# A change to a kernel

A Trainium2 kernel in raw Bass. Each change is traced through the code before it is run; then its result is given, and at the end why.

## The inputs

From the reference program:

~~~python
D_MODEL = 1024
BATCH = 1
SEQ = 2048
DEPTH = 1
MIX_W = 256
N_BRANCH = 4
CONV_A = 3
SC_HEADS = 4
POOL_WINDOWS = (2, 4, 8, 16)
POOL_GROUPS = len(POOL_WINDOWS)
POOL_GC = MIX_W // POOL_GROUPS
S5_GROUP_CH = 16
S5_GROUPS = MIX_W // S5_GROUP_CH
S5_STATE = 64
S5_EIG_CLIP = -1e-4
LRU_HEADS = 4
LRU_HD = MIX_W // LRU_HEADS
LRU_CONV = 4
LRU_C = 8.0
COLS_A = 3 * MIX_W
COLS_B = MIX_W
COLS_C = MIX_W
COLS_D = 2 * MIX_W
IN_COLS = COLS_A + COLS_B + COLS_C + COLS_D
N_GROUPS = 4
EXP_PER_GROUP = 8
N_EXPERTS = N_GROUPS * EXP_PER_GROUP
TOP_K = 2
D_EXPERT = 512
MOE_BLOCK = 128
EPS = 1e-6
kernel_name = "hybrid_gated_conv_pool_s5_rglru_hmoe"
~~~

The reference program's inputs, by name, type and shape:

~~~text
x: float32 [1, 2048, 1024]
norm1_g: float32 [1, 1024]
w_in: float32 [1, 1024, 1792]
conv_a_w: float32 [1, 3, 256]
pool_w: float32 [1, 4, 64, 64]
pool_b: float32 [1, 4, 64]
pool_scale: float32 [1, 256]
s5_lambda_re: float32 [1, 16, 64]
s5_lambda_im: float32 [1, 16, 64]
s5_log_step: float32 [1, 16]
s5_b_re: float32 [1, 16, 64, 16]
s5_b_im: float32 [1, 16, 64, 16]
s5_c_re: float32 [1, 16, 16, 64]
s5_c_im: float32 [1, 16, 16, 64]
s5_d: float32 [1, 256]
s5_glu_w: float32 [1, 256, 256]
s5_glu_b: float32 [1, 256]
lru_conv_w: float32 [1, 4, 256]
lru_conv_b: float32 [1, 256]
lru_wa: float32 [1, 4, 64, 64]
lru_ba: float32 [1, 4, 64]
lru_wx: float32 [1, 4, 64, 64]
lru_bx: float32 [1, 4, 64]
lru_lambda: float32 [1, 256]
merge_gate_w: float32 [1, 1024, 4096]
merge_gate_b: float32 [1, 4096]
branch_w: float32 [1, 4, 256, 1024]
w_out: float32 [1, 1024, 1024]
norm2_g: float32 [1, 1024]
router_group_w: float32 [1, 1024, 4]
router_group_b: float32 [1, 4]
router_expert_w: float32 [1, 1024, 32]
router_expert_b: float32 [1, 32]
expert_w1: float32 [1, 32, 1024, 512]
expert_w3: float32 [1, 32, 1024, 512]
expert_w2: float32 [1, 32, 512, 1024]
final_norm_g: float32 [1024]
~~~

## The kernel

This version passes the check below. Parts that the changes do not touch are left out, as marked.

~~~python
import math
from contextlib import ExitStack
import concourse.bass as bass
from concourse import mybir
F32 = mybir.dt.float32
F32R = mybir.dt.float32r
I32 = mybir.dt.int32
U32 = mybir.dt.uint32
ALU = mybir.AluOpType
ACT = mybir.ActivationFunctionType
AX = mybir.AxisListType
ds = bass.ds
P = 128
T = 2048
D = 1024
KD = D // P
# ... lines 17 to 19 left out
NBR = 4
G, EPG = 4, 8
E = G * EPG
DE = 512
FE = DE // P
R = G + E
HB = P // 2
PARTS = 5
BOTH, HIGH, LOW = slice(0, P), slice(HB, HB + P), slice(HB + P, HB + 2 * P)
NSTEP = (T - P) // HB
NB = 94
# ... lines 31 to 34 left out
class Ring:
# ... lines 36 to 39 left out
    def bank(self, use):
# ... lines 41 to 43 left out
class Steps:
    def __init__(self, eng, sem, per=0):
        self.eng, self.sem, self.per, self.n, self.base = eng, sem, per, 0, 0
# ... lines 47 to 51 left out
    def settle(self):
        self.eng.wait_ge(self.sem, self.base + self.n)
# ... lines 54 to 76 left out
def mix_branches(nc, io, dram, held_sems):
    CT = 512
    CH = T // CT
# ... lines 80 to 85 left out
    with ExitStack() as ctx:
        def sb(name, shape, dt=F32):
            return ctx.enter_context(nc.sbuf_tensor(name, shape, dt))
        def sem(name):
            held_sems.append(nc.alloc_semaphore(name))
            return held_sems[-1]
        ps = [ctx.enter_context(nc.psum_tensor(f"mixps{i}", [P, CT], F32)) for i in range(8)]
# ... lines 93 to 102 left out
        gr = Ring(sem("act_tile_full"), sem("act_tile_free"), ps[0:2], g_uses)
        br = Ring(sem("dve_tile_full"), sem("dve_tile_free"), ps[2:4], b_uses)
# ... lines 105 to 108 left out
        ident = sb("ident", [P, P])
# ... lines 110 to 133 left out
        xT = sb("xT", [P, KD, CT])
# ... lines 135 to 167 left out
        y_full, y_free, y_pre, y_sq, y_u, y_t, yg_full, glu_t = (sem("y_full"), sem("y_free"), sem("y_pre"), sem("y_sq"),
# ... lines 169 to 214 left out
        def _(sp):
# ... lines 216 to 219 left out
            def load_x(first):
                for t in range(TC):
                    sp.dma_start(xin[:, t], io["x"][0, ds(first + t * P, P), :]).then_inc(x_in[t], 16)
            def store_xT(first):
                sp.dma_start(dram["xT"][:, :, ds(first, CT)].rearrange("k p t -> p k t"), xT[:]).then_inc(xT_out, 16)
# ... lines 225 to 228 left out
            sp.dma_start(g1[:], io["norm1_g"][0].rearrange("(k p) -> p k", p=P), allow_slow_non_contiguous=True).then_inc(g1_in, 16)
            for dst, src in angle_params:
                sp.dma_start(dst, src, allow_slow_non_contiguous=True).then_inc(angle_in, 16)
            for i in range(len(FIRST_F)):
                load_win(i)
            for dst, src in params:
                sp.dma_start(dst, src, allow_slow_non_contiguous=True).then_inc(par_in, 16)
            sp.wait_ge(bd_zero, 1)
            for i, nm in enumerate(("pool_w", "lru_wa", "lru_wx")):
                for g in range(4):
                    q = 64 * (g % 2)
                    sp.dma_start(bd[q:q + 64, i, g // 2, q:q + 64], io[nm][0, g]).then_inc(bd_in, 16)
# ... lines 241 to 249 left out
            def trip(c, last):
                gb, bb = held(sp, c * GPER + PRE), held(sp, c * BPER)
                c8 = held(sp, c * 8)
                ahead, nxt = held(sp, ((c + 2) % CH) * CT), held(sp, c * CT + CT)
# ... lines 254 to 270 left out
                for i, b in enumerate((1, 3, 0, 2)):
                    sp.wait_ge(ys_full, c8 + 2 * i + 2)
                    sp.sem_inc(passed, 1)
                    sp.dma_start(dram["ys"][b, :, :, ds(c * CT, CT)].rearrange("j p t -> p j t"), ys[:, b]).then_inc(ys_out[b], 16)
# ... lines 275 to 283 left out
        def _(pool):
            pool.memset(bd[:], 0.0).then_inc(bd_zero, 1)
            pool.memset(ident[:], 0.0).then_inc(idz, 1)
# ... lines 287 to 308 left out
        def _(act):
# ... lines 310 to 315 left out
            def scale_rows(c):
                act.wait_ge(rst_set, c + 1)
                for t in range(TC):
                    act.activation(xin[:, t], xin[:, t], ACT.Copy, scale=rst[:, t:t + 1]).then_inc(xh_full, 1)
            def copy_xT(c, base):
                act.wait_ge(xT_out, c * 16 + 16)
                for k in range(KD):
                    act.wait_ge(gr.full, base + k + 1)
                    act.activation(xT[:, k], gr.bank(("t", k))[:], ACT.Copy, scale=g1[:, k:k + 1]).then_inc(gr.free, 1)
            def evac_first(c):
                for f in FIRST_F:
                    act.wait_ge(gr.full, first_turn(c, f))
                    act.activation(DST[f], gr.bank(("f", f))[:], ACT.Copy).then_inc(gr.free, 1)
# ... lines 329 to 338 left out
            for i in range(2):
                for u in range(2):
                    act.activation(BT[i][:, u], ps[4 + i][:, u * P:(u + 1) * P], ACT.Copy).then_inc(pre_a, 1)
                    act.activation(CTr[i][:, u], ps[6 + i][:, u * P:(u + 1) * P], ACT.Copy,
                                   scale=(1.0 if i == 0 else -1.0)).then_inc(pre_a, 1)
            def trip(c, last):
                gb, c8 = held(act, c * GPER + PRE), held(act, c * 8)
                def evac(dst, f):
                    act.wait_ge(gr.full, gb + gr.turn(("f", f)))
                    act.activation(dst, gr.bank(("f", f))[:], ACT.Copy).then_inc(gr.free, 1)
                for n, f in enumerate(SLOT_F):
                    if f in (4, 5):
                        continue
                    if f in (12, 13):
                        act.wait_ge(gr.full, gb + gr.turn(("f", f)))
                        act.activation(lq[:, f - 12], gr.bank(("f", f))[:], ACT.Square).then_inc(lru_a, 1)
# ... lines 355 to 368 left out
                    if n == 5:
                        for j in range(2):
                            act.wait_ge(gl_u, c * 2 + j + 1)
                            act.activation(lq[:, j], lq[:, j], ACT.Tanh, scale=GELU_S).then_inc(gl_t, 1)
                    if n == 7:
                        for j in range(2):
                            act.wait_ge(lru_q, c * 2 + j + 1)
                            act.activation(lru[:, j, 3], lru[:, j, 3], ACT.Sqrt, scale=-0.25).then_inc(lru_m, 1)
# ... lines 377 to 385 left out
                for j in range(2):
                    act.wait_ge(y_u, c * 2 + j + 1)
                    act.activation(yq[:, j], yq[:, j], ACT.Tanh, scale=GELU_S).then_inc(y_t, 1)
# ... lines 389 to 402 left out
        def _(pe):
# ... lines 404 to 411 left out
            def turn_x(c, base):
                pe.wait_ge(xh_full, c * TC + TC)
                for k in range(KD):
                    pe.wait_ge(gr.free, base + k + 1)
                    for t in range(TC):
                        last = pe.transpose(gr.bank(("t", k))[:, t * P:(t + 1) * P], xin[:, t, k * P:(k + 1) * P], ident[:])
                    last.then_inc(gr.full, 1)
# ... lines 419 to 434 left out
            def trip(c, last_trip):
                gb, bb, sb_ = held(pe, c * GPER + PRE), held(pe, c * BPER), held(pe, c * NS)
                pe.wait_ge(gr.free, first_turn(c, 9) + 2)
                for n, f in enumerate(SLOT_F):
# ... lines 439 to 447 left out
                    if n == 3:
                        for j in range(2):
                            pe.wait_ge(xc_full, c * 2 + j + 1)
                            for i, nm in enumerate(("r", "i")):
                                pe.wait_ge(gr.free, gb + gr.turn((nm, j)))
                                pe.matmul(gr.bank((nm, j))[:], bd[:, 1 + i, j], xc[:, j], start=True, stop=True).then_inc(gr.full, 1)
                    if n == 7:
                        for j in range(2):
                            pe.wait_ge(pooled, c * 2 + j + 1)
                            pe.wait_ge(br.free, bb + br.turn(("pool", j)))
                            pe.matmul(br.bank(("pool", j))[:], bd[:, 0, j], ys[:, 1, j], start=True, stop=True).then_inc(br.full, 1)
                    if 2 <= n < NS + 2:
                        s = n - 2
                        u, q = s // 4, 32 * (s % 4)
                        if s % 4 == 0:
                            pe.wait_ge(y_free, c * 2 + u + 1)
# ... lines 464 to 481 left out
        def _(dve):
# ... lines 483 to 486 left out
            dve.sem_inc(y_free, 1)
# ... lines 488 to 535 left out
            dve.tensor_copy(tcos[:, :, 0:1], pt(CO).unsqueeze(2)).then_inc(unit_rot, 1)
            dve.tensor_copy(tsin[:, :, 0:1], pt(ST).unsqueeze(2)).then_inc(unit_rot, 1)
# ... lines 538 to 600 left out
            def trip(c, last):
# ... lines 602 to 684 left out
                def conv_a(j):
                    stood(2 + j)
                    dve.wait_ge(br.full, bb + br.turn(("f", 4 + j)))
                    dve.tensor_tensor(va[:, j, 2:2 + CT], br.bank(("f", 4 + j))[:], bgcg[:, 2 + j], ALU.mult).then_inc(br.free, 1)
# ... lines 689 to 698 left out
                def y_in(u):
                    dve.wait_ge(y_full, cs + 4 * u + 4)
                    dve.scalar_tensor_tensor(yg[:, u], su[:, u], vec[:, SD, u:u + 1], yps[:], ALU.mult, ALU.add).then_inc(y_free, 1)
                    dve.wait_ge(y_free, c2 + u + 2)
# ... lines 703 to 743 left out
            with dve.Fori(0, CH - 1) as c:
                trip(c, False)
            trip(CH - 1, True)
def merge_branches(nc, io, dram, logits, done_sems):
    TM = 512
    TRIPS = T // TM
# ... lines 750 to 755 left out
    PIECE = 4
    PIECES = (KD + 2 * NBR) // PIECE
    SU = NBR
    assert PIECES == MT == 4
    with ExitStack() as ctx:
        def sb(name, shape, dt=F32):
            return ctx.enter_context(nc.sbuf_tensor(name, shape, dt))
        def sem(name):
            return ctx.enter_context(nc.semaphore(name))
        ps = [ctx.enter_context(nc.psum_tensor(f"mrgps{i}", [P, 512], F32)) for i in range(5)]
        act_hi, act_lo = sb("act_hi", [P, KD + 2 * NBR, TM], F32R), sb("act_lo", [P, KD + 2 * NBR, TM], F32R)
        act_raw = sb("act_raw", [P, 2, PIECE * TM])
        merged = sb("merged", [P, KD, TM])
        wout = sb("wout", [P, KD, D])
        w_raw = sb("w_raw", [P, NBR, WK, P])
        w_hi, w_lo = sb("w_hi", [P, 2, WK, P], F32R), sb("w_lo", [P, 2, WK, P], F32R)
        gt, tmp = sb("gt", [P, TM]), sb("tmp", [P, TM])
        xr, xn = sb("xr", [P, 2, D]), sb("xn", [P, 2, D])
        xnT = sb("xnT", [P, KD, P])
        sqj = sb("sqj", [P, D])
        g2 = sb("g2", [P, D])
        rw = sb("rw", [P, KD, R])
        rb = sb("rb", [P, R])
# ... lines 779 to 784 stand in the diff
        r_full, r_free = sem("router_full"), sem("router_free")
        par_in, idz, idn = sem("m_params_in"), sem("m_ident_zero"), sem("m_ident")
        w_in, w_hi_set, w_split = [sem(f"mw_in{k}") for k in range(NBR)], sem("w_hi_set"), sem("w_split")
        act_in, act_hi_set, act_split = [sem(f"acts_in{i}") for i in range(2)], sem("act_hi_set"), sem("act_split")
        wout_in = sem("wout_in")
        x_in, h_out, n_out = ([sem(f"{n}{i}") for i in range(2)] for n in ("xr_in", "h_out", "n_out"))
        h_done, sq_done, n_full = sem("h_done"), sem("h_squared"), sem("xn_full")
        half_b, dstep, passed = sem("half_bias"), sem("m_dve_step"), sem("m_passed")
        nc.clear_and_free_semaphores(done_sems)
        block = ctx.enter_context(nc.Block())
        params = ((mb[:], io["merge_gate_b"][0].rearrange("(k d p) -> p k d", k=NBR, p=P)),
                  (g2[:], io["norm2_g"][0:1].partition_broadcast(P)),
                  (rw[:, :, 0:G], io["router_group_w"][0].rearrange("(k p) n -> p k n", p=P)),
                  (rw[:, :, G:R], io["router_expert_w"][0].rearrange("(k p) n -> p k n", p=P)),
                  (rb[:, 0:G], io["router_group_b"][0:1].partition_broadcast(P)),
                  (rb[:, G:R], io["router_expert_b"][0:1].partition_broadcast(P)))
        @block.sync
        def _(sp):
            def load_piece(m, c):
                cols = ds(m * TM, TM)
                if c < PIECES // 2:
                    src = dram["xT"][PIECE * c:PIECE * (c + 1), :, cols].rearrange("k p t -> p k t")
                else:
                    b = 2 * (c - PIECES // 2)
                    src = dram["ys"][b:b + 2, :, :, cols].rearrange("b j p t -> p (b j) t")
                sp.dma_start(act_raw[:, c % 2].rearrange("p (k t) -> p k t", t=TM), src).then_inc(act_in[c % 2], 16)
            def load_weights(k, d):
                sp.dma_start(w_raw[:, k, 0:KD], io["merge_gate_w"][0, :, ds(k * D + d * P, P)].rearrange("(k p) n -> p k n", p=P))\
                  .then_inc(w_in[k], 16)
                sp.dma_start(w_raw[:, k, KD:WK], io["branch_w"][0, k, :, ds(d * P, P)].rearrange("(k p) n -> p k n", p=P))\
# ... lines 815 to 823 left out
            for dst, src in params:
                sp.dma_start(dst, src, allow_slow_non_contiguous=True).then_inc(par_in, 16)
            sp.dma_start(wout[:], io["w_out"][0].rearrange("(k p) n -> p k n", p=P)).then_inc(wout_in, 16)
# ... lines 827 to 829 left out
            with sp.Fori(0, TRIPS) as m:
                with sp.Fori(0, KD) as d:
                    for k in range(NBR):
                        sp.wait_ge(w_split, (m * KD + d) * SU + (k + 1))
                        load_weights(k, (d + 1) % KD)
                m8 = sp.snap(m * MT)
                def load_x(t):
                    sp.wait_ge(h_out[t % 2], 16 * (MT // 2) * m + 16 * (t // 2) + 16)
                    sp.dma_start(xr[:, t % 2], io["x"][0, ds(m * TM + t * P, P), :]).then_inc(x_in[t % 2], 16)
                load_x(0)
                load_x(1)
                for c in range(2):
                    sp.wait_ge(act_split, m * PIECES + (PIECES + c - 1))
                    load_piece((m + 1) % TRIPS, c)
                for t in range(MT):
                    if t + 2 < PIECES:
                        sp.wait_ge(act_split, m * PIECES + (PIECES + t + 1))
                        load_piece((m + 1) % TRIPS, t + 2)
                    sp.wait_ge(h_done, m8 + t + 1)
                    sp.dma_start(dram["h"][ds(m * TM + t * P, P), :], xr[:, t % 2]).then_inc(h_out[t % 2], 16)
                    sp.wait_ge(n_full, m8 + t + 1)
                    sp.dma_start(dram["xn"][ds(m * TM + t * P, P), :], xn[:, t % 2]).then_inc(n_out[t % 2], 16)
                    if t + 2 < MT:
                        load_x(t + 2)
            for i in range(2):
                sp.wait_ge(h_out[i], 16 + 16 * TRIPS * MT // 2)
                sp.wait_ge(n_out[i], 16 + 16 * TRIPS * MT // 2)
            for k in range(NBR):
                sp.wait_ge(w_in[k], 32 * (1 + TRIPS * KD))
        @block.gpsimd
        def _(pool):
            pool.memset(ident[:], 0.0).then_inc(idz, 1)
# ... lines 862 to 867 stand in the diff
            def piece_high(n, c):
                act.wait_ge(act_in[c % 2], n * 16)
                act.sem_inc(passed, 1)
                act.activation(act_hi[:, PIECE * c:PIECE * (c + 1)].rearrange("p k t -> p (k t)"), act_raw[:, c % 2],
                               ACT.Copy).then_inc(act_hi_set, 1)
            def weights_high(n, k):
                act.wait_ge(w_in[k], n * 32)
                act.sem_inc(passed, 1)
                act.activation(w_hi[:, k % 2].rearrange("p k n -> p (k n)"), w_raw[:, k].rearrange("p k n -> p (k n)"),
                               ACT.Copy).then_inc(w_hi_set, 1)
            piece_high(1, 0)
            weights_high(1, 0)
# ... lines 880 to 882 left out
            with act.Fori(0, TRIPS) as m:
                with act.Fori(0, KD) as d:
                    gb = act.snap(m * GPER + d * SU)
                    md = act.snap(m * KD + d)
                    for k in range(NBR):
# ... lines 888 to 891 left out
                        act.activation(gt[:], gbank[k % 2][:], ACT.Tanh, scale=0.5, bias=mb[:, k, ds(d, 1)]).then_inc(g_free, 1)
                gb = act.snap(m * GPER + KD * SU)
# ... lines 894 to 898 left out
                def turn(t):
                    act.wait_ge(r_full, m8 + t + 1)
                    for h in range(2):
                        act.wait_ge(g_full, gb + 2 * t + h + 1)
                        act.activation(xnT[:, 4 * h:4 * h + 4, :].rearrange("p k t -> p (k t)"), gbank[h][:],
                                       ACT.Copy).then_inc(g_free, 1)
# ... lines 905 to 913 left out
        def _(pe):
            pe.sem_inc(r_full, 1)
            pe.wait_ge(idn, 1)
            with pe.Fori(0, TRIPS) as m:
                with pe.Fori(0, KD) as d:
                    base = pe.snap(m * GPER + d * SU)
                    first = pe.snap((m * KD + d) * SU)
                    pieces = pe.snap(m * PIECES + 1)
                    def product(bank, k, w_tiles, a_tile):
                        for kk in w_tiles:
# ... lines 924 to 926 left out
                            for w, x in ((w_hi, act_hi), (w_hi, act_lo), (w_lo, act_hi)):
                                last = pe.matmul(bank[:], w[:, k % 2, kk], x[:, a], start=(kk == w_tiles[0] and x is act_hi and w is w_hi),
                                                 stop=(kk == w_tiles[-1] and w is w_lo))
                        return last
                    for k in range(NBR):
                        pe.wait_ge(w_split, first + k + 1)
                        pe.wait_ge(g_free, base + k + 1)
                        product(gbank[k % 2], k, range(KD), 0).then_inc(g_full, 1)
# ... lines 935 to 973 left out
        def _(dve):
# ... lines 975 to 977 left out
            def piece_low(n, c):
                dve.wait_ge(act_hi_set, n)
                hi = act_hi[:, PIECE * c:PIECE * (c + 1)].rearrange("p k t -> p (k t)")
                dve.tensor_tensor(act_lo[:, PIECE * c:PIECE * (c + 1)].rearrange("p k t -> p (k t)"), act_raw[:, c % 2],
                                  hi.bitcast(F32), ALU.subtract).then_inc(act_split, 1)
            def weights_low(n, k):
                dve.wait_ge(w_hi_set, n)
                hi, lo = (w[:, k % 2].rearrange("p k n -> p (k n)") for w in (w_hi, w_lo))
                dve.tensor_tensor(lo, w_raw[:, k].rearrange("p k n -> p (k n)"), hi.bitcast(F32), ALU.subtract).then_inc(w_split, 1)
# ... lines 987 to 993 left out
            with dve.Fori(0, TRIPS) as m:
# ... lines 995 to 1030 left out
                def logit(t):
                    dve.wait_ge(r_full, m8 + t + 2)
                    dve.tensor_tensor(logits[:, ds(m8 + t, 1), :].rearrange("p a r -> p (a r)"), rps[:, 0:R], rb[:], ALU.add).then_inc(r_free, 1)
# ... lines 1034 to 1046 left out
def route(nc, logits, table, pos, wts, ends, wt):
    with ExitStack() as ctx:
        def sb(name, shape, dt=F32):
            return ctx.enter_context(nc.sbuf_tensor(name, shape, dt))
        def sem(name):
            return ctx.enter_context(nc.semaphore(name))
# ... lines 1053 to 1078 left out
        def _(pool):
            kw = dict(allow_small_or_imprecise_dtypes=True)
            pool.iota(io_g[:], [[1, G]], base=0, channel_multiplier=0, **kw).then_inc(consts, 1)
            pool.iota(io_e[:], [[1, E]], base=0, channel_multiplier=0, **kw).then_inc(consts, 1)
# ... lines 1083 to 1085 left out
            pool.iota(io_over[:], [[HB, NSTEP]], base=P, channel_multiplier=0, **kw).then_inc(consts, 1)
# ... lines 1087 to 1120 left out
        def _(dve):
# ... lines 1122 to 1140 left out
            for g in range(G):
                s.mark(TTc(em[:, :, EPG * g:EPG * (g + 1)], lgE[:, :, EPG * g:EPG * (g + 1)],
                           gd[:, :, g:g + 1].to_broadcast([P, TT, EPG]), ALU.add))
            s.settle()
            s.link(dve.tensor_reduce(m1[:], em[:], AX.X, ALU.max))
            first_hot(oh[0][:], em[:], m1[:], io_e[:], E, eq[:], ei[:, :, 0])
# ... lines 1147 to 1149 left out
            first_hot(oh[1][:], em[:], m2[:], io_e[:], E, eq[:], ei[:, :, 1])
# ... lines 1151 to 1163 left out
            s.link(TTc(big[:], cnt[:].unsqueeze(2).to_broadcast([P, E, NSTEP]), io_over[:].unsqueeze(1).to_broadcast([P, E, NSTEP]), ALU.is_gt))
# ... lines 1165 to 1168 left out
            s.mark(dve.memset(ends[:, 0:1], 0))
            s.mark(dve.tensor_copy(ends[:, 1:E + 1], nbi[:]))
            s.link(dve.tensor_scalar(nbe[:], nbi[:], -1.0, float(RANKS), ALU.add, ALU.mult))
            s.link(TTc(off[:].rearrange("p t e -> p (t e)"), rank_ps[:], cum[:].rearrange("p t e -> p (t e)"), ALU.add))
            s.link(TTc(off[:], off[:], row(nbe[:], E), ALU.add))
# ... lines 1174 to 1178 left out
            s.mark(dve.tensor_scalar(posq[:], pos[:], HB.bit_length() - 1, RANKS // HB - 1, ALU.logical_shift_right, ALU.bitwise_and))
# ... lines 1180 to 1186 left out
            s.link(dve.scalar_tensor_tensor(slotf[:], backm[:], -float(HB), slotf[:], ALU.mult, ALU.add))
            s.link(TTc(ei[:], ei[:], blkf[:], ALU.add))
            s.link(dve.scalar_tensor_tensor(posf[:], ei[:], float(HB), slotf[:], ALU.mult, ALU.add))
# ... lines 1190 to 1194 left out
                dve.sem_inc(uv_ready, 1)
            dve.wait_ge(tab_ready, 1)
            s.link(dve.tensor_copy(table[:], tab_ps[:, 0:NBT]))
class ExpertWeights:
    def __init__(self, ctx, nc, io):
        def sb(name, shape, dt):
            return ctx.enter_context(nc.sbuf_tensor(name, shape, dt))
        def sem(name):
            return ctx.enter_context(nc.semaphore(name))
        self.io = io
        self.raw13, self.hi13, self.lo13 = (sb(f"w13_{n}", [P, 4, KD * P * 2], dt) for n, dt in (("raw", F32), ("hi", F32R), ("lo", F32R)))
        self.raw2, self.hi2, self.lo2 = (sb(f"w2_{n}", [P, FE, D], dt) for n, dt in (("raw", F32), ("hi", F32R), ("lo", F32R)))
        self.in13, self.in2 = [sem(f"w13_in{i}") for i in range(4)], sem("w2_in")
# ... lines 1208 to 1216 stand in the diff
        act.wait_ge(self.in13[i], e * 16 + 16)
        act.activation(self.hi13[:, i], self.raw13[:, i], ACT.Copy).then_inc(self.high13, 1)
    def write_high2(self, act, e):
        act.wait_ge(self.in2, e * 16 + 16)
        for f in range(FE):
            act.activation(self.hi2[:, f], self.raw2[:, f], ACT.Copy).then_inc(self.high2, 1)
    def write_low13(self, eng, e, i):
        eng.wait_ge(self.high13, e * 4 + (i + 1))
        eng.tensor_tensor(self.lo13[:, i], self.raw13[:, i], self.hi13[:, i].bitcast(F32), ALU.subtract).then_inc(self.split13, 1)
    def write_low2(self, eng, e):
        for f in range(FE):
            eng.wait_ge(self.high2, e * 4 + (f + 1))
            eng.tensor_tensor(self.lo2[:, f], self.raw2[:, f], self.hi2[:, f].bitcast(F32), ALU.subtract).then_inc(self.split2, 1)
def run_experts(nc, dram, table, ends, wt):
    HC = 256
    with ExitStack() as ctx:
        def sb(name, shape, dt=F32):
            return ctx.enter_context(nc.sbuf_tensor(name, shape, dt))
# ... lines 1235 to 1251 stand in the diff
        h_turned, h_high, h_split = sem("h_turned"), sem("h_high"), sem("h_split")
        y_ps, y_free, y_out = sem("y_psum"), sem("y_read"), [sem(f"y_out{i}") for i in range(2)]
        high_set, sum_set, y_high_set, x_both = sem("h_high_set"), sem("h_sum_set"), sem("y_high_set"), sem("x_both")
        passed = sem("x_passed")
        block = ctx.enter_context(nc.Block())
        def over_blocks(eng, half_block, block_of):
            def expert(e, split):
                b0 = eng.value_load(ends[0:1, ds(e, 1)], min_val=0, max_val=NB - 1)
                b1 = eng.value_load(ends[0:1, ds(e + 1, 1)], min_val=1, max_val=NB - 1)
                last = eng.snap(b1 - 1)
                with eng.If(b0 < last):
                    with eng.Fori(b0, last) as g:
                        half_block(g, e)
                block_of(last, e, split)
            with eng.Fori(0, E - 1) as e:
                expert(e, True)
# ... lines 1268 to 1289 stand in the diff
                pool.wait_ge(turned, g * 2 + 2)
                pool.sem_inc(passed, 1)
                pool.tensor_copy(idx[:], table[:, ds(g, 1)]).then_inc(idx_set, 1)
                pool.wait_ge(idx_set, g + 1)
                pool.sem_inc(passed, 1)
                pool.indirect_dma_start(xg[:], None, dram["xn"], bass.IndirectOffsetOnAxis(idx[:], 0)).then_inc(gathered, 16)
            def half_block(g, e):
                gather(g + 2)
            def one(g, e, split):
                gather(g + 2)
                if split:
                    wt.write_low2(pool, pool.snap(e + 1))
            gather(0)
            pool.memset(ident[:], 0.0).then_inc(idz, 1)
# ... lines 1304 to 1310 stand in the diff
            pool.wait_ge(gathered, total * 16 + 32)
            pool.sem_inc(passed, 1)
        @block.tensor
        def _(pe):
            def turn_x(g, h):
                if h == 0:
                    pe.wait_ge(gathered, g * 16 + 16)
                for k in range(4):
                    last = pe.transpose(tbank[h][:, k * P:(k + 1) * P], xg[:, (4 * h + k) * P:(4 * h + k + 1) * P], ident[:])
                last.then_inc(turned, 1)
# ... lines 1321 to 1376 stand in the diff
            turn_x(0, 0)
            turn_x(0, 1)
            with pe.Fori(0, E) as e:
                b0 = pe.value_load(ends[0:1, ds(e, 1)], min_val=0, max_val=NB - 1)
                b1 = pe.value_load(ends[0:1, ds(e + 1, 1)], min_val=1, max_val=NB - 1)
                e4 = pe.snap(e * 4)
                final = pe.snap(b1 - 1)
                with pe.If(b0 < final):
                    with pe.Fori(b0, final) as g:
                        half_block(g, e4)
                one(final, e4)
# ... lines 1388 to 1422 stand in the diff
                for n in range(2):
                    act.wait_ge(y_free, g * 2 + (n + 4))
# ... lines 1425 to 1443 stand in the diff
                    act.wait_ge(y_out[n], g * 16 + 16)
                    act.activation(ysb[:, n], ybank[n][:], ACT.Copy, scale=0.5).then_inc(y_free, 1)
                    act.wait_ge(y_free, g * 2 + (n + 4))
                    act.dma_start(dram["y"][ds(act.snap(g + e) * HB, P), n * 512:(n + 1) * 512], ysb[:, n]).then_inc(y_out[n], 16)
                if nxt is not None:
                    wt.write_high2(act, nxt)
            high_x(0, 0)
            high_x(0, 1)
            over_blocks(act, half_block, one)
            total = act.value_load(ends[0:1, E:E + 1], min_val=1, max_val=NB - 1)
            for n in range(2):
                act.wait_ge(y_out[n], total * 16 + 16)
            act.sem_inc(passed, 1)
        @block.vector
        def _(dve):
            dve.memset(hg[:], 0.0).then_inc(gated, 1)
# ... lines 1460 to 1484 stand in the diff
                turned_x = tbank[h][:].rearrange("p (k t) -> p k t", t=P)
                hi, lo, lo_half = (xT[:, 4 * h:4 * h + 4, part] for part in (HIGH, LOW, slice(0, HB)))
# ... lines 1487 to 1515 stand in the diff
            over_blocks(dve, half_block, one)
def combine(nc, io, dram, pos, wts, out):
    with ExitStack() as ctx:
        def sb(name, shape, dt=F32):
            return ctx.enter_context(nc.sbuf_tensor(name, shape, dt))
        def sem(name):
            return ctx.enter_context(nc.semaphore(name))
        B, Q = 8, 2
        y = [sb(f"cy{k}", [P, B, D]) for k in range(2)]
        h = sb("ch", [P, B, D])
        o = sb("co", [P, B, D])
        sqj = sb("csq", [P, 2, D])
        fg = sb("fg", [P, D])
# ... lines 1529 to 1536 left out
        def _(sp):
            def load_h(i):
                sp.dma_start(h[:, i % B], dram["h"][i * P:(i + 1) * P, :]).then_inc(h_in[i % B // Q], 16)
            for i in range(B):
                load_h(i)
                if i == 1:
                    sp.dma_start(fg[:], io["final_norm_g"].rearrange("(a n) -> a n", a=1).partition_broadcast(P)).then_inc(fg_in, 16)
# ... lines 1544 to 1551 left out
        def _(pool):
# ... lines 1553 to 1555 left out
            for i in range(TT):
# ... lines 1557 to 1559 left out
                for k in range(2):
                    pool.indirect_dma_start(y[k][:, b], None, dram["y"], bass.IndirectOffsetOnAxis(idx[:, k, i:i + 1], 0)).then_inc(y_in[b], 16)
# ... lines 1562 to 1570 left out
        def _(dve):
# ... lines 1572 to 1579 left out
            def norms(q):
                first = q * Q
                four = slice(first % B, first % B + Q)
                dve.wait_ge(sq, first + Q)
                s.link(dve.tensor_scalar(msq[:, four], ssq[:, four], 1.0 / D, EPS, ALU.mult, ALU.add))
# ... lines 1585 to 1597 left out
def trunk(nc, io, out):
    dram = {
        "xT": nc.dram_tensor("xn1_feature_major", [KD, P, T], F32, kind="Internal").ap(),
        "ys": nc.dram_tensor("branches", [NBR, 2, P, T], F32, kind="Internal").ap(),
        "h": nc.dram_tensor("residual", [T, D], F32, kind="Internal").ap(),
        "xn": nc.dram_tensor("xn2", [T, D], F32, kind="Internal").ap(),
        "y": nc.dram_tensor("expert_rows", [(NB + E) * HB, D], F32, kind="Internal").ap(),
    }
    with ExitStack() as ctx:
# ... lines 1607 to 1609 left out
        ends = ctx.enter_context(nc.sbuf_tensor("ends", [P, E + 1], I32))
        mix_sems = []
        mix_branches(nc, io, dram, mix_sems)
        with nc.sbuf_tensor("logits", [P, TT, R], F32) as logits:
            merge_branches(nc, io, dram, logits, mix_sems)
            with ExitStack() as weights_ctx:
                wt = ExpertWeights(weights_ctx, nc, io)
# ... lines 1617 to 1623 left out
def kernel(**inputs):
# ... lines 1625 to 1629 left out
    arrays, io = {}, {}
    for name in _INS:
        a = _np.ascontiguousarray(inputs[name])
        arrays[f"in_{name}_dram"] = a
        io[name] = nc.dram_tensor(f"in_{name}_dram", a.shape, _mybir.dt.from_np(a.dtype), kind="ExternalInput").ap()
# ... lines 1635 to 1638 left out
~~~

## The check

Each version is built for the chip and then run in the instruction-level simulator with its race detector on. The run must end, and the outputs must be finite and agree with the reference within bounds. A version can fail by a data race, a semaphore race, a deadlock, NaN or inf, wrong values, a read of memory that it has not written, or a refusal by the build. The simulator fills memory that was never written with NaN and refuses most reads of bytes that still belong to an earlier tile.

## Change 1, to the kernel above

~~~diff
--- before.py
+++ after.py
@@ -779,6 +779,9 @@
         mb = sb("mb", [P, NBR, KD])
         ident = sb("m_ident", [P, P])
         ssq, msq, rst, rh, rt = (sb(f"m_st{i}", [P, 2]) for i in range(5))
+        FILL = (NB + E) * HB // (TRIPS * KD)
+        zeros = sb("zeros", [FILL // 2, 256])
+        zeros_set, zeros_out = sem("zeros_set"), sem("zeros_out")
         GPER = BPER = KD * SU + 2 * MT
         g_full, g_free, b_full, b_free = sem("gate_full"), sem("gate_free"), sem("prod_full"), sem("prod_free")
         gbank, bbank, rps = ps[0:2], ps[2:4], ps[4]
@@ -862,6 +865,13 @@
             pool.wait_ge(idz, 1)
             pool.affine_select(out=ident[:], in_=ident[:], compare_op=ALU.not_equal, fill=1.0, base=0,
                                pattern=[[-1, P]], channel_multiplier=1).then_inc(idn, 1)
+            pool.memset(zeros[:], 0.0).then_inc(zeros_set, 1)
+            pool.wait_ge(zeros_set, 1)
+            with pool.Fori(0, TRIPS * KD) as i:
+                pool.wait_ge(w_split, i * SU + 1)
+                pool.dma_start(dram["y"][ds(i * FILL, FILL), :].rearrange("(p r) (q n) -> p (r q) n", r=2, n=256),
+                               zeros[:].unsqueeze(1).to_broadcast([FILL // 2, 2 * D // 256, 256])).then_inc(zeros_out, 16)
+            pool.wait_ge(zeros_out, 16 * TRIPS * KD)
         @block.scalar
         def _(act):
             act.sem_inc(g_free, 2)
@@ -1208,9 +1218,9 @@
         self.last13, self.last2 = self.lo13, self.lo2
         self.high13, self.split13, self.high2, self.split2 = sem("w13_high"), sem("w13_split"), sem("w2_high"), sem("w2_split")
     def load13(self, eng, e, i):
-        j, name = i // 2, ("expert_w1", "expert_w3")[i % 2]
-        src = self.io[name][0, ds(e, 1), :, j * 256:(j + 1) * 256].rearrange("o (k p) n -> p (o k) n", p=P)
-        eng.dma_start(self.raw13[:, i].rearrange("p (k n) -> p k n", n=256), src).then_inc(self.in13[i], 16)
+        name, q = ("expert_w1", "expert_w3")[i // 2], KD * P // 2 * (i % 2)
+        src = self.io[name][0, ds(e, 1), q:q + KD * P // 2, :].rearrange("o (k p) n -> p (o k) n", p=P)
+        eng.dma_start(self.raw13[:, i].rearrange("p (k n) -> p k n", n=DE), src).then_inc(self.in13[i], 16)
     def load2(self, eng, e):
         eng.dma_start(self.raw2[:], self.io["expert_w2"][0, ds(e, 1)].rearrange("o (k p) n -> p (o k) n", p=P)).then_inc(self.in2, 16)
     def write_high13(self, act, e, i):
@@ -1235,17 +1245,16 @@
         def sem(name):
             return ctx.enter_context(nc.semaphore(name))
         ps = [ctx.enter_context(nc.psum_tensor(f"exps{i}", [P, 512], F32)) for i in range(8)]
-        tbank, hbank, gbank, ybank = ps[0:2], ps[2:4], ps[4:6], ps[6:8]
+        tbank, gate_ps, up_ps, tail_ps, ybank = ps[0:2], ps[2], ps[3:5], ps[5], ps[6:8]
+        hbank = (tail_ps, gate_ps)
         xg = sb("xg", [P, D])
         xT = sb("xT_parts", [P, KD, PARTS * HB], F32R)
         idx = sb("idx", [P, 1], I32)
-        th, gg, hg = sb("th", [P, 2, HC]), sb("gg", [P, 2, HC]), sb("hg", [P, 2, HC])
+        th, gg, hg = sb("th", [P, DE]), sb("gg", [P, DE]), sb("hg", [P, 2, HC])
         hT = sb("hT_parts", [P, FE, PARTS * HB], F32R)
-        hrow, hs, yrow = (sb(n, [HB, 2, 512]) for n in ("h_high_rows", "h_sums", "y_high_rows"))
+        hrow, yrow = (sb(n, [HB, 2, 512]) for n in ("h_high_rows", "y_high_rows"))
         ysb = sb("ysb", [P, 2, 512])
         ident = sb("x_ident", [P, P])
-        zeros = sb("zeros", [HB, D])
-        zeros_set, zeros_out = sem("zeros_set"), sem("zeros_out")
         idz, idn = sem("x_ident_zero"), sem("x_ident_set")
         idx_set, gathered, turned, x_high, x_split = sem("idx_set"), sem("gathered"), sem("x_turned"), sem("x_high"), sem("x_split")
         h_ps, tanh_d, gate_d, gated = sem("h_psum"), sem("h_tanh"), sem("h_gate"), sem("h_gated")
@@ -1268,22 +1277,12 @@
             expert(E - 1, False)
         @block.sync
         def _(sp):
-            total = sp.value_load(ends[0:1, E:E + 1], min_val=1, max_val=NB - 1)
-            def fill(n):
-                with sp.If(total + n < NB):
-                    sp.dma_start(dram["y"][ds((n * -1 + (NB + E - 1)) * HB, HB), :], zeros[:]).then_inc(zeros_out, 16)
-            sp.wait_ge(zeros_set, 1)
             with sp.Fori(0, E - 1) as e:
                 for i in range(4):
                     sp.wait_ge(wt.split13, e * 4 + (i + 1))
                     wt.load13(sp, e + 1, i)
                 sp.wait_ge(wt.split2, e * 4 + 4)
                 wt.load2(sp, e + 1)
-                fill(e * 2)
-                fill(e * 2 + 1)
-            with sp.Fori(0, total) as g:
-                sp.sem_inc(zeros_out, 16)
-            sp.wait_ge(zeros_out, NB * 16)
         @block.gpsimd
         def _(pool):
             def gather(g):
@@ -1304,7 +1303,6 @@
             pool.wait_ge(idz, 1)
             pool.affine_select(out=ident[:], in_=ident[:], compare_op=ALU.not_equal, fill=1.0, base=0,
                                pattern=[[-1, P]], channel_multiplier=1).then_inc(idn, 1)
-            pool.memset(zeros[:], 0.0).then_inc(zeros_set, 1)
             gather(1)
             over_blocks(pool, half_block, one)
             total = pool.value_load(ends[0:1, E:E + 1], min_val=1, max_val=NB - 1)
@@ -1321,56 +1319,52 @@
             def turn_h(g, j):
                 pe.wait_ge(gated, g * 2 + (j + 4))
                 for c in range(2):
-                    last = pe.transpose(gbank[j][:, c * P:(c + 1) * P], hg[:, j, c * P:(c + 1) * P], ident[:])
+                    last = pe.transpose(hbank[j][:, c * P:(c + 1) * P], hg[:, j, c * P:(c + 1) * P], ident[:])
                 last.then_inc(h_turned, 1)
-            def expand(g, e4, products):
+            def expand(bank, w, cols, e4, products):
+                for k in range(KD):
+                    if k % 4 == 0:
+                        pe.wait_ge(wt.split13, e4 + (2 * w + k // 4 + 1))
+                    part = slice(k % 4 * DE + cols.start, k % 4 * DE + cols.stop)
+                    for n, (x, weights) in enumerate(products(xT, k, wt.hi13, wt.lo13)):
+                        last = pe.matmul(bank[:, 0:cols.stop - cols.start], x, weights[:, 2 * w + k // 4, part],
+                                         start=(k + n == 0), stop=(k == KD - 1 and weights is wt.last13))
+                last.then_inc(h_ps, 1)
+            def contract(g, f, products):
+                if f % 2 == 0:
+                    pe.wait_ge(h_split, g * 2 + (f // 2 + 2))
+                for c in range(2):
+                    if f == 0:
+                        pe.wait_ge(y_free, g * 2 + (c + 2))
+                    for n, (x, weights) in enumerate(products(hT, f, wt.hi2, wt.lo2)):
+                        last = pe.matmul(ybank[c][:], x, weights[:, f, c * 512:(c + 1) * 512],
+                                         start=(f + n == 0), stop=(f == FE - 1 and weights is wt.last2))
+                    if f == FE - 1:
+                        last.then_inc(y_ps, 1)
+            def products_of(g, e4, products):
+                expand(gate_ps, 0, slice(0, DE), e4, products)
                 for j in range(2):
-                    pe.wait_ge(gated, g * 2 + (j + 2))
-                    for w in range(2):
-                        pe.wait_ge(wt.split13, e4 + (2 * j + w + 1))
-                        for k in range(KD):
-                            cols = slice(k * HC, (k + 1) * HC)
-                            for n, (x, weights) in enumerate(products(xT, k, wt.hi13, wt.lo13)):
-                                last = pe.matmul(hbank[j][:, w * HC:(w + 1) * HC], x, weights[:, 2 * j + w, cols],
-                                                 start=(k + n == 0), stop=(k == KD - 1 and weights is wt.last13))
-                    last.then_inc(h_ps, 1)
-            def contract(g, j, products):
-                pe.wait_ge(h_split, g * 2 + (j + 2))
-                for f in (2 * j, 2 * j + 1):
-                    for c in range(2):
-                        if f == 0:
-                            pe.wait_ge(y_free, g * 2 + (c + 2))
-                        for n, (x, weights) in enumerate(products(hT, f, wt.hi2, wt.lo2)):
-                            last = pe.matmul(ybank[c][:], x, weights[:, f, c * 512:(c + 1) * 512],
-                                             start=(f + n == 0), stop=(f == FE - 1 and weights is wt.last2))
-                        if f == FE - 1:
-                            last.then_inc(y_ps, 1)
+                    expand(up_ps[j], 1, slice(j * HC, (j + 1) * HC), e4, products)
+                turn_h(g, 0)
+                turn_x(g + 1, 0)
+                turn_x(g + 1, 1)
+                pe.wait_ge(wt.split2, e4 + 4)
+                contract(g, 0, products)
+                turn_h(g, 1)
+                for f in range(1, FE):
+                    contract(g, f, products)
             def block_products(parts, k, hi, lo):
                 return (parts[:, k, HIGH], hi), (parts[:, k, LOW], hi), (parts[:, k, HIGH], lo)
             def half_products(parts, k, hi, lo):
                 return (parts[:, k, BOTH], hi), (parts[:, k, BOTH], lo)
             def half_block(g, e4):
                 pe.wait_ge(x_both, g * 2 + 2)
-                expand(g, e4, half_products)
-                turn_h(g, 0)
-                turn_x(g + 1, 0)
-                pe.wait_ge(wt.split2, e4 + 4)
-                contract(g, 0, half_products)
-                turn_h(g, 1)
-                turn_x(g + 1, 1)
-                contract(g, 1, half_products)
+                products_of(g, e4, half_products)
             def one(g, e4):
                 pe.wait_ge(x_split, g * 2 + 2)
-                expand(g, e4, block_products)
-                turn_h(g, 0)
-                turn_x(g + 1, 0)
-                turn_x(g + 1, 1)
-                turn_h(g, 1)
-                pe.wait_ge(wt.split2, e4 + 4)
-                contract(g, 0, block_products)
-                contract(g, 1, block_products)
+                products_of(g, e4, block_products)
             pe.sem_inc(turned, 2)
-            pe.sem_inc(h_ps, 1)
+            pe.sem_inc(h_ps, 2)
             pe.sem_inc(h_turned, 1)
             pe.sem_inc(y_ps, 1)
             pe.wait_ge(idn, 1)
@@ -1388,35 +1382,35 @@
         @block.scalar
         def _(act):
             act.sem_inc(y_free, 3)
-            act.sem_inc(tanh_d, 1)
             act.sem_inc(h_high, 1)
             for n in range(2):
                 act.sem_inc(y_out[n], 16)
             def high_x(g, h):
                 act.wait_ge(turned, g * 2 + (h + 3))
                 act.activation(xT[:, 4 * h:4 * h + 4, HIGH], tbank[h][:].rearrange("p (k t) -> p k t", t=P), ACT.Copy).then_inc(x_high, 1)
-            def tanh(g, j):
-                act.wait_ge(h_ps, g * 2 + (j + 2))
-                act.activation(th[:, j], hbank[j][:, 0:HC], ACT.Tanh, scale=0.5).then_inc(tanh_d, 1)
+            def tanh(g):
+                act.wait_ge(h_ps, g * 3 + 3)
+                act.activation(th[:], gate_ps[:], ACT.Tanh, scale=0.5).then_inc(tanh_d, 1)
+            def half_tanh(g):
+                act.wait_ge(h_ps, g * 3 + 3)
+                act.activation(hrow[:, 0], gate_ps[HB:P, :], ACT.Copy).then_inc(high_set, 1)
+                act.wait_ge(sum_set, g * 3 + 1)
+                act.activation(th[0:HB], gate_ps[0:HB, :], ACT.Tanh, scale=0.5).then_inc(tanh_d, 1)
             def high_rows(g, j):
-                act.wait_ge(h_ps, g * 2 + (j + 2))
-                act.activation(hrow[:, j], hbank[j][HB:P, :], ACT.Copy).then_inc(high_set, 1)
-            def half_tanh(g, j):
-                act.wait_ge(sum_set, g * 2 + (j + 1))
-                act.activation(th[0:HB, j], hs[:, j, 0:HC], ACT.Tanh, scale=0.5).then_inc(tanh_d, 1)
+                act.wait_ge(h_ps, g * 3 + (j + 4))
+                act.activation(hrow[:, 1, j * HC:(j + 1) * HC], up_ps[j][HB:P, 0:HC], ACT.Copy).then_inc(high_set, 1)
             def high_h(g, j, n):
                 act.wait_ge(h_turned, g * 2 + (j + 2))
-                act.activation(hT[:, 2 * j:2 * j + 2, HIGH][:, :, 0:n], gbank[j][:, 0:HC].rearrange("p (f t) -> p f t", t=P)[:, :, 0:n],
+                act.activation(hT[:, 2 * j:2 * j + 2, HIGH][:, :, 0:n], hbank[j][:, 0:HC].rearrange("p (f t) -> p f t", t=P)[:, :, 0:n],
                                ACT.Copy).then_inc(h_high, 1)
             def half_block(g, e):
+                half_tanh(g)
                 high_rows(g, 0)
-                half_tanh(g, 0)
                 high_rows(g, 1)
                 high_h(g, 0, HB)
-                half_tanh(g, 1)
                 high_x(g + 1, 0)
+                high_x(g + 1, 1)
                 high_h(g, 1, HB)
-                high_x(g + 1, 1)
                 for n in range(2):
                     act.wait_ge(y_ps, g * 2 + (n + 2))
                     act.activation(yrow[:, n], ybank[n][HB:P, :], ACT.Copy, scale=0.5).then_inc(y_high_set, 1)
@@ -1425,19 +1419,15 @@
                     act.dma_start(dram["y"][ds(act.snap(g + e) * HB, HB), n * 512:(n + 1) * 512], ysb[0:HB, n]).then_inc(y_out[n], 16)
             def one(g, e, split):
                 nxt = act.snap(e + 1) if split else None
-                tanh(g, 0)
-                if nxt is not None:
-                    for i in range(2):
-                        wt.write_high13(act, nxt, i)
-                tanh(g, 1)
-                act.sem_inc(high_set, 2)
+                tanh(g)
+                act.sem_inc(high_set, 3)
                 act.sem_inc(y_high_set, 2)
                 high_h(g, 0, P)
                 high_x(g + 1, 0)
                 high_x(g + 1, 1)
                 high_h(g, 1, P)
                 if nxt is not None:
-                    for i in range(2, 4):
+                    for i in range(4):
                         wt.write_high13(act, nxt, i)
                 for n in range(2):
                     act.wait_ge(y_ps, g * 2 + (n + 2))
@@ -1460,25 +1450,31 @@
             dve.wait_ge(gated, 1)
             dve.sem_inc(gated, 2)
             dve.sem_inc(h_split, 1)
-            dve.sem_inc(gate_d, 1)
-            def gate(g, j):
-                dve.wait_ge(tanh_d, g * 2 + (j + 2))
-                dve.scalar_tensor_tensor(gg[:, j], th[:, j], 1.0, hbank[j][:, 0:HC], ALU.add, ALU.mult).then_inc(gate_d, 1)
-                dve.wait_ge(gate_d, g * 2 + (j + 2))
-                dve.tensor_tensor(hg[:, j], gg[:, j], hbank[j][:, HC:2 * HC], ALU.mult).then_inc(gated, 1)
-            def half_gate(g, j):
-                dve.wait_ge(high_set, g * 2 + (j + 1))
-                dve.tensor_tensor(hs[:, j], hbank[j][0:HB, :], hrow[:, j], ALU.add).then_inc(sum_set, 1)
-                dve.wait_ge(tanh_d, g * 2 + (j + 2))
-                dve.wait_ge(sum_set, g * 2 + (j + 1))
-                dve.scalar_tensor_tensor(gg[0:HB, j], th[0:HB, j], 1.0, hs[:, j, 0:HC], ALU.add, ALU.mult).then_inc(gate_d, 1)
-                dve.wait_ge(gate_d, g * 2 + (j + 2))
-                dve.tensor_tensor(hg[0:HB, j], gg[0:HB, j], hs[:, j, HC:2 * HC], ALU.mult).then_inc(gated, 1)
+            def gate(g):
+                dve.wait_ge(tanh_d, g + 1)
+                dve.scalar_tensor_tensor(gg[:], th[:], 1.0, gate_ps[:], ALU.add, ALU.mult).then_inc(gate_d, 1)
+            def gate_up(g, j):
+                dve.wait_ge(gate_d, g + 1)
+                dve.wait_ge(h_ps, g * 3 + (j + 4))
+                dve.tensor_tensor(hg[:, j], gg[:, j * HC:(j + 1) * HC], up_ps[j][:, 0:HC], ALU.mult).then_inc(gated, 1)
+            def half_gate(g):
+                dve.wait_ge(high_set, g * 3 + 1)
+                dve.tensor_tensor(gate_ps[0:HB, :], gate_ps[0:HB, :], hrow[:, 0], ALU.add).then_inc(sum_set, 1)
+                dve.wait_ge(tanh_d, g + 1)
+                dve.wait_ge(sum_set, g * 3 + 1)
+                dve.scalar_tensor_tensor(gg[0:HB], th[0:HB], 1.0, gate_ps[0:HB, :], ALU.add, ALU.mult).then_inc(gate_d, 1)
+            def half_gate_up(g, j):
+                cols = slice(j * HC, (j + 1) * HC)
+                dve.wait_ge(high_set, g * 3 + (j + 2))
+                dve.tensor_tensor(up_ps[j][0:HB, 0:HC], up_ps[j][0:HB, 0:HC], hrow[:, 1, cols], ALU.add).then_inc(sum_set, 1)
+                dve.wait_ge(gate_d, g + 1)
+                dve.wait_ge(sum_set, g * 3 + (j + 2))
+                dve.tensor_tensor(hg[0:HB, j], gg[0:HB, cols], up_ps[j][0:HB, 0:HC], ALU.mult).then_inc(gated, 1)
             def low_h(g, j, n):
                 dve.wait_ge(h_high, g * 2 + (j + 2))
                 hi = hT[:, 2 * j:2 * j + 2, HIGH][:, :, 0:n]
                 lo = hT[:, 2 * j:2 * j + 2, LOW if n == P else slice(0, HB)]
-                dve.tensor_tensor(lo, gbank[j][:, 0:HC].rearrange("p (f t) -> p f t", t=P)[:, :, 0:n], hi.bitcast(F32),
+                dve.tensor_tensor(lo, hbank[j][:, 0:HC].rearrange("p (f t) -> p f t", t=P)[:, :, 0:n], hi.bitcast(F32),
                                   ALU.subtract).then_inc(h_split, 1)
             def low_x(g, h):
                 dve.wait_ge(x_high, g * 2 + (h + 1))
@@ -1487,29 +1483,29 @@
                 dve.tensor_tensor(lo_half, turned_x[:, :, 0:HB], hi[:, :, 0:HB].bitcast(F32), ALU.subtract).then_inc(x_both, 1)
                 dve.tensor_tensor(lo, turned_x, hi.bitcast(F32), ALU.subtract).then_inc(x_split, 1)
             def half_block(g, e):
-                half_gate(g, 0)
-                half_gate(g, 1)
+                half_gate(g)
+                half_gate_up(g, 0)
+                half_gate_up(g, 1)
                 low_h(g, 0, HB)
                 low_x(g + 1, 0)
+                low_x(g + 1, 1)
                 low_h(g, 1, HB)
-                low_x(g + 1, 1)
                 for n in range(2):
                     dve.wait_ge(y_high_set, g * 2 + (n + 1))
                     dve.wait_ge(y_out[n], g * 16 + 16)
                     dve.scalar_tensor_tensor(ysb[0:HB, n], ybank[n][0:HB, :], 0.5, yrow[:, n], ALU.mult, ALU.add).then_inc(y_free, 1)
             def one(g, e, split):
                 nxt = dve.snap(e + 1) if split else None
-                gate(g, 0)
-                if nxt is not None:
-                    wt.write_low13(dve, nxt, 0)
-                gate(g, 1)
-                dve.sem_inc(sum_set, 2)
+                gate(g)
+                gate_up(g, 0)
+                gate_up(g, 1)
+                dve.sem_inc(sum_set, 3)
                 low_h(g, 0, P)
                 low_x(g + 1, 0)
                 low_x(g + 1, 1)
                 low_h(g, 1, P)
                 if nxt is not None:
-                    for i in range(1, 4):
+                    for i in range(4):
                         wt.write_low13(dve, nxt, i)
             low_x(0, 0)
             low_x(0, 1)
~~~

### Trace

1. The diff, hunk by hunk.
 - Merge setup: adds `FILL`, `zeros` [FILL//2, 256], `zeros_set`, `zeros_out`.
 - Merge pool: memset, then a loop of fills of `dram["y"]` paced by `w_split`.
 - `load13`: the four tiles become w1 rows low/high, w3 rows low/high.
 - Expert buffers: `gate_ps`=ps2, `up_ps`=ps3,ps4, `tail_ps`=ps5, `hbank=(tail_ps, gate_ps)`. `hs` and the old `zeros` go. `th`, `gg` become [P, 512].
 - Expert sync: the fill and its waits go. Pool: the memset goes.
 - PE: new `expand`, `contract`, `products_of`; `h_ps` starts at 2.
 - Scalar and Vector: one tanh and one gate per block; `high_set` and `sum_set` step by 3; the `tanh_d` and `gate_d` seeds go.

2. Fill geometry. TRIPS = 4, KD = 8, so FILL = 126*64/32 = 252. Trip 0 writes rows 0..251, trip 16 starts at 4032, trip 31 ends at 31*252+252 = 8064 = (94+32)*64. The destination is [126, 8, 256]; r has step 1024 and q has 4 steps of 256, so (r q) merges at step 256. The source is [126, 1, 256] broadcast to [126, 8, 256]. Shapes agree, no element is named twice, and every row is covered.

3. Fill synchronisation. The memset increments `zeros_set` and the pool waits for 1 before any DMA. `w_split` waits run 1, 5, ..., 125; the Vector engine reaches at least 128, since PE waits for `first + k + 1`. The 32 DMAs share `zeros_out`, which could blur intermediate counts, but the only wait is for the full 512. It stands at the end of the pool's block, before the experts write `y`.

4. Does the merge SBUF still fit? `act_hi`+`act_lo` 65536, `act_raw` 16384, `merged` 16384, `wout` 32768, `w_raw` 20480 (WK = 10, from the 256 branch rows), `w_hi`+`w_lo` 20480, `gt`+`tmp` 4096, `xr`+`xn` 16384, `xnT`, `sqj`, `g2` 12288, `rw` 1152, `rb` 144, `mb` 128, `ident` 512, statistics 40: 206776. With `zeros` 1024, `logits` 2304 and `ends` 132 the sum is 210236. The Trainium skill's SBUF page gives about 208 KiB usable. That leaves about 2,600 for the table, positions and weights, whose allocation is left out; 94-odd int32 plus two small [P, 32] tensors come to about 640. It appears to fit. The expert phase shrinks by `hs` and `zeros`.

5. `load13`. Tile i holds 512 rows as k=4 by n=512, 2048 values, equal to KD*P*2. `expand` reads tile `2*w + k//4`, columns `k%4*DE + cols`. For k=5, w=1 that is tile 3, columns 512 onward: w3 row block 5. Waits `e4 + (2w + k//4 + 1)` are 1,2 for the gate and 3,4 for up, matching the order in which the low parts are produced.

6. `h_ps`. Start 2, three increments a block: gate at 3g+3, up at 3g+4 and 3g+5. Scalar waits `g*3 + 3` and `g*3 + (j + 4)`; Vector waits `g*3 + (j + 4)`. All match at g=0 (3,4,5) and at g=10 (33,34,35). `tanh_d` and `gate_d` count one per block from 0, and the waits are g+1.

7. Is `gate_ps` overwritten too early? `turn_h(g, 1)` writes ps2 after `gated >= 2g+5`. `gated` starts at 3, so that is `gate_up(g,1)`, behind `gate_d`, which is behind `tanh_d`. All readers of the gate are done. The next `expand` into ps2 follows `contract(g, 2)`, which waits `h_split >= 2g+3`, the end of `low_h(g,1)`; `high_h(g,1)` finished before it through `h_high`. Closed. Tail bank ps5 is reused after `contract(g,0)` waited 2g+2. `up_ps[j]` is reused after `gated` 2g+4+j.

8. Half blocks and bank conflicts. Scalar reads `gate_ps[HB:P]`, giving `high_set` 3g+1; Vector then adds in place, giving `sum_set` 3g+1; Scalar then takes tanh, giving `tanh_d`; Vector waits for that and for `sum_set` before its multiply. The two engines alternate on ps2. For up, Vector waits `high_set` 3g+2+j before touching ps3 or ps4, while Scalar may read the other bank only. Vector has one PSUM tensor input in each instruction, and its PSUM writes are fp32 into already written bytes. Full blocks add 3 to both counters. Those bare increments follow waits that already depend on the previous block's counts, so no wait can be met by the wrong increment.

9. SBUF reuse. `tanh(g+1)` writes `th` after `h_ps` 3g+6, which PE reaches only past its wait on `gated` 2g+5, so `gate(g)` has read `th`. The same chain covers `gg`, `hrow` and, through PE's in-order matmuls, `hg`. `hT[2:4]` is written by `high_h(g,1)` while PE may contract f=1; those are different bytes. `hT[0:2]` for g+1 waits on `h_turned`, behind all of g's contraction.

10. Moved `turn_x(g + 1, 1)` in half blocks. The block began on `x_both` only, so could `low_x(g,1)`'s full-width subtraction still read `tbank[1]`? PE first waits `gated` 2g+4 in `turn_h(g, 0)`. That increment is on a later Vector instruction, and the skill describes the Vector queue as strict FIFO. The earlier read is finished. `xT` is overwritten only after `turned`, after all of `expand(g)`. Transposes read `xg` after `gathered`, and `gather(g+2)` waits `turned` 2g+6.

11. Deadlock. PE: turn_h0, both turn_x, split2, contract 0, turn_h1, contract 1..3. Scalar: high_h0, high_x0, high_x1, high_h1. Vector: the same order of lows. `contract(g,0)` needs `low_h(g,0)`, which precedes anything requiring `turn_h1`. `y_free` waits 2g+2, 2g+3 are met by the previous block. Could split2 block? The low part of w2 for e is issued in `one` of e-1 after a gather that needs only turn_x, already before PE's split2 wait. Weight splits for e+1 come after `high_h(g,1)`, so `expand` has finished with `hi13` and `lo13`.

12. Removed fill waits. `zeros_out` on sync guarded only the fill. All of `y` is now zero before the experts start. Blocks write at `(g+e)*HB`; a final block takes 128 rows, and the next expert starts at final+e+2, so blocks do not overlap.

13. Arithmetic. The half path sums low and high rows before tanh and the up product, then halves on evacuation; the full path keeps (tanh+1)*gate*up*0.5. Values should match. No fault was found. The riskiest access is PE's transpose into `gate_ps`, closed by `pe.wait_ge(gated, g * 2 + (j + 4))` and by `h_split` on the way back. The remaining doubt is the space in step 4 and the new pool DMA's acceptance. The forecast is that the version passes.

Verdict before the run: it passes the check (chance of passing: 85 in 100).

### Result

The version passed the check. It also gave the right result on a Trainium2 chip.

## Why change 1 passed

A near version read memory that it had not written, or went out of bounds:

~~~text
RuntimeError: Attempt to read data for sbuf tensor th (id: 138) accessed memory that's potentially conflicting with
  - cum (line 1060, 
~~~

From that version to this one:

~~~diff
--- before.py
+++ after.py
@@ -1383,5 +1383,4 @@
         def _(act):
             act.sem_inc(y_free, 3)
-            act.sem_inc(tanh_d, 1)
             act.sem_inc(h_high, 1)
             for n in range(2):
~~~

The easiest place to break is the first read of `th`. The old waits were `dve.wait_ge(tanh_d, g * 2 + (j + 2))`, which with a seed of 1 let nothing through early. The new ones are `dve.wait_ge(tanh_d, g + 1)`, so the count must start at 0. At g=0 the wait asks for 1, and only the tanh that writes `th` can supply it, because `act.sem_inc(tanh_d, 1)` is gone. `gate_d` loses its seed for the same wait form.

The near version kept that one tanh seed. The wait at g=0 was then met before any tanh. The other Vector waits in front of this read, in either path, do not cover the tanh, so Vector could read `th` unwritten. The message says so: a read of `th` hit memory conflicting with `cum`, the routing tensor that likely held those bytes before. In later blocks the seed would leave the wait one tanh short too (not run).

The rule comes from the code's own counts: where the first data wait asks for a single write, as here, the seed must equal the awaited value minus that write's increment (one here). `h_ps` follows it: `pe.sem_inc(h_ps, 2)`, then a first wait at 3.

The trace in hindsight. Step 6 decided it: it starts `tanh_d` and `gate_d` at 0, with one increment a block and waits at g+1. Step 4 used `WK`, which is not printed, and guessed about 640 bytes for tensors whose allocation is left out; the build settles that the space suffices. The pass also settles the doubt about the pool DMA's acceptance. Step 13 named the transpose into `gate_ps` as the riskiest access, while the near run points at the first read of `th`, which step 6 had already closed.

To carry over. When a change alters how many increments a semaphore gets per block, recompute its seed with its waits: at block 0 the seed must stand below the first value that a reader awaits by at least the increments up to the last write it needs (one, for `tanh_d`), or the first reader can run ahead of the writer.
